# A change to a kernel

A Trainium2 kernel in raw Bass. Each change is traced through the code before it is run; then its result is given, and at the end why.

## The inputs

From the reference program:

~~~python
D_MODEL = 1024
BATCH = 1
SEQ = 256
DEPTH = 1
DEC_BATCH = 8
DEC_SEQ = 8
PAST_LEN = 2048
PAGE_SIZE = 128
MIX_WIDTH = D_MODEL
POOL_WIDTH = MIX_WIDTH // 2
GMLP_WIDTH = MIX_WIDTH - POOL_WIDTH
POOL_WINDOWS = (2, 4, 8, 16)
N_POOL_GROUPS = len(POOL_WINDOWS)
POOL_GROUP = POOL_WIDTH // N_POOL_GROUPS
POOL_HIST = max(POOL_WINDOWS) - 1
CHUNK = 128
N_GMLP_HEADS = 4
GMLP_HEAD = GMLP_WIDTH // N_GMLP_HEADS
IN_WIDTH = POOL_WIDTH + 2 * GMLP_WIDTH
N_EXPERT_GROUPS = 4
EXPERTS_PER_GROUP = 8
N_EXPERTS = N_EXPERT_GROUPS * EXPERTS_PER_GROUP
TOP_K_INNER = 2
D_EXPERT = D_MODEL // 2
PLE_DIM = 256
EPS = 1e-6
kernel_name = 'hybrid_pool_gmlp_hmoe_decode_step'
_drawn_inputs = setup_inputs
def setup_inputs(seed: int = 0) -> dict:
    key = jax.random.key(seed)
    ks = jax.random.split(key, 32)
    f = jnp.float32
    nrm = lambda k, shape, s: jax.random.normal(k, shape, f) * s
    gain = lambda k, shape: 1.0 + 0.05 * jax.random.normal(k, shape, f)
    return {
        'x_prompt': nrm(ks[0], (BATCH, SEQ, D_MODEL), 1.0),
        'x_sample': nrm(ks[1], (DEC_BATCH, DEC_SEQ, D_MODEL), 1.0),
        'state_pool': nrm(ks[2], (DEPTH, DEC_BATCH, POOL_HIST, POOL_WIDTH), 0.5),
        'p_prompt': nrm(ks[3], (DEPTH, BATCH, SEQ, PLE_DIM), 1.0),
        'p_sample': nrm(ks[4], (DEPTH, DEC_BATCH, DEC_SEQ, PLE_DIM), 1.0),
        'g_mix': gain(ks[5], (DEPTH, D_MODEL)),
        'w_in': nrm(ks[6], (DEPTH, D_MODEL, IN_WIDTH), D_MODEL ** -0.5),
        'w_pool': nrm(ks[7], (DEPTH, N_POOL_GROUPS, POOL_GROUP, POOL_GROUP), POOL_GROUP ** -0.5),
        'pool_scale': gain(ks[8], (DEPTH, POOL_WIDTH)),
        'g_v': gain(ks[9], (DEPTH, GMLP_WIDTH)),
        'b_v': nrm(ks[10], (DEPTH, GMLP_WIDTH), 0.02),
        'w_spatial': nrm(ks[11], (DEPTH, N_GMLP_HEADS, CHUNK, CHUNK), CHUNK ** -0.5),
        'b_spatial': gain(ks[12], (DEPTH, N_GMLP_HEADS, CHUNK)),
        'w_out': nrm(ks[13], (DEPTH, MIX_WIDTH, D_MODEL), MIX_WIDTH ** -0.5),
        'g_ffn': gain(ks[14], (DEPTH, D_MODEL)),
        'w_rg': nrm(ks[15], (DEPTH, D_MODEL, N_EXPERT_GROUPS), D_MODEL ** -0.5),
        'b_rg': nrm(ks[16], (DEPTH, N_EXPERT_GROUPS), 0.01),
        'w_re': nrm(ks[17], (DEPTH, D_MODEL, N_EXPERTS), D_MODEL ** -0.5),
        'b_re': nrm(ks[18], (DEPTH, N_EXPERTS), 0.01),
        'w_eg': nrm(ks[19], (DEPTH, N_EXPERTS, D_MODEL, D_EXPERT), D_MODEL ** -0.5),
        'w_eu': nrm(ks[20], (DEPTH, N_EXPERTS, D_MODEL, D_EXPERT), D_MODEL ** -0.5),
        'w_ed': nrm(ks[21], (DEPTH, N_EXPERTS, D_EXPERT, D_MODEL), D_EXPERT ** -0.5),
        'w_ple': nrm(ks[22], (DEPTH, PLE_DIM, D_MODEL), PLE_DIM ** -0.5),
        'g_ple': gain(ks[23], (DEPTH, D_MODEL)),
        'w_ple_gate': nrm(ks[24], (DEPTH, D_MODEL, D_MODEL), D_MODEL ** -0.5),
        'g_final': gain(ks[25], (D_MODEL,)),
    }
def setup_inputs(seed=0):
    import zlib
    import numpy as np
    out = dict(_drawn_inputs(seed))
    spreads = {}
    factors = {'b_v': 2.726, 'b_rg': 4.766, 'b_re': 5.126, 'g_ple': 7.73}
    for name, (base, spread) in spreads.items():
        noise = np.random.default_rng([zlib.crc32(name.encode()), seed]).standard_normal(out[name].shape)
        drawn = base * np.exp(spread * noise) if base else spread * noise
        out[name] = __import__('jax').numpy.asarray(drawn.astype(out[name].dtype))
    for name, factor in factors.items():
        out[name] = (out[name] * factor).astype(out[name].dtype)
    return out
~~~

## The kernel

This version passes the check below. Parts that the changes do not touch are left out, as marked.

~~~python
from contextlib import ExitStack
import numpy as np
import concourse.bass as bass
from concourse import mybir
from concourse.alu_op_type import AluOpType as ALU
ACT = mybir.ActivationFunctionType
AX = mybir.AxisListType
F32 = mybir.dt.float32
F32R = mybir.dt.float32r
BF16 = mybir.dt.bfloat16
I32 = mybir.dt.int32
U32 = mybir.dt.uint32
P = 128
D = 1024
KC = D // P
SEQ, DEC_B, DEC_L = 256, 8, 8
NS = DEC_B * DEC_L
NT = SEQ + NS
# ... lines 19 to 26 left out
NE = 32
# ... lines 28 to 30 left out
SLOTS = 48
PASSES = -(-NT // SLOTS)
HALF = 64
ODD_END = HALF + SLOTS
PAIRS = NE // 2
# ... lines 36 to 42 left out
ROUNDS = PAIRS + 1
HI_RING, LO_RING = 4, 3
NOWHERE = 4096.0
EMPTY = 1024
def need(eng, sem, value):
    if not (isinstance(value, int) and value <= 0):
        eng.wait_ge(sem, value)
# ... lines 50 to 56 left out
def build(nc, x_prompt, x_sample, state_pool, p_prompt, p_sample, g_mix, w_in, w_pool, pool_scale,
# ... lines 58 to 61 left out
    with ctx:
        ctx.enter_context(nc.allow_non_contiguous_dma(reason="small transposed weights"))
        def sem(name):
            return ctx.enter_context(nc.semaphore(name))
        hn_rows = nc.dram_tensor("hn_rows", (NT, D), F32, kind="Internal").ap()
        moe_rows, more_rows = (nc.dram_tensor(name, (2 * NT, D), F32, kind="Internal").ap()
# ... lines 68 to 76 left out
        def sb(name, shape, dt=F32, stack=ctx):
            return stack.enter_context(nc.sbuf_tensor(name, shape, dt))
        ring = sb("ring", [P, RING, MBLOCKS * BLOCK])
        h = sb("h", [P, TILES, D])
        ple = sb("ple", [P, TILES, D])
        with ExitStack() as early:
            w_ple_sb = sb("w_ple_sb", [P, 2, D], stack=early)
        lo_third = sb("lo_third", [P, SPLITS[0] * BLOCK], F32R)
        xg = sb("xg", [P, D])
        ident = sb("ident", [P, P])
        fold = sb("fold", [P, SLOTS])
        stat = sb("stat", [P, 16, TILES])
        cw = sb("cw", [P, 2, TILES])
        g_cols = sb("g_cols", [P, 3, KC])
        place = sb("place", [P, TILES, NE])
        tok = sb("tok", [P, TILES, 3], BF16)
        e_row = sb("e_row", [P, NE])
# ... lines 94 to 100 stand in the diff
            def sa(name, shape, dt=F32):
                return sb(name, shape, dt, mixer)
            perm = sa("perm", [P, TILES, KC, P])
            nT = sa("nT", [P, KC, TILES * P])
            mixT = sa("mixT", [P, KC, NT])
            vt = sa("vt", [P, TILES, W])
            g_row = sa("g_row", [P, D])
            wsT = sa("wsT", [P, NG, P])
            rt = sa("rt", [P, KC, NG + NE])
            cols = sa("cols", [P, 4 + 4 * 16 + 16 + 6 * TILES + 2 * TILES])
            b_row = sa("b_row", [P, NG + NE])
            bss_row = sa("bss", [1, NG * NS])
# ... lines 113 to 115 left out
        with ExitStack() as experts:
            hi_all = sb("hi", [P, HI_RING // 2 * sum(SPLITS) * BLOCK], F32R, experts)
            lo_pair = sb("lo", [P, 2, SPLITS[0] * BLOCK], F32R, experts)
            xr = sb("xr", [P, KC, 2, 2, HALF], F32R, experts)
            xz = sb("xz", [P, 2, P], F32, experts)
            h32 = sb("h32", [P, 4, P], F32, experts)
            hr = sb("hr", [P, 4, 2, HALF], F32R, experts)
            gu = sb("gu", [P, 2, 4, P], F32, experts)
            sg = sb("sg", [P, 4, SLOTS], F32, experts)
            yo = sb("yo", [P, D], F32, experts)
            comb = sb("comb", [P, NT], F32, experts)
# ... lines 127 to 153 left out
        root_row = late_row[:, 0:NT]
        diag = late_row[:, NT:NT + TILES * P].rearrange("p (t q) -> p t q", t=TILES)
        ones = late_row[:, NT + TILES * P:NT + (TILES + 1) * P]
# ... lines 157 to 172 left out
        n_sel = TILES * NE * HALF // 2
        memb = win_flat[:, 256:256 + TILES * NE // 2].bitcast(BF16).rearrange("p (t e) -> p t e", t=TILES)
        lg_all = win_flat[:, 320:320 + TILES * (NG + NE)].rearrange("p (t n) -> p t n", t=TILES)
        at = 1280
# ... lines 177 to 180 left out
        slot_no = win_flat[:, at:at + HALF // 2].bitcast(BF16)
# ... lines 182 to 193 left out
        top_u, g_u = take_t(8).bitcast(U32), take_t(8).bitcast(U32)
# ... lines 195 to 198 left out
        r_a, r_b = (em.rearrange("p t e -> p (t e)")[:, n * PAIRS:(n + 1) * PAIRS] for n in range(2))
        taken[0] += taken[0] % 2
        before, ones_b = low_ones[:, 0, :], low_ones[:, 1, :]
# ... lines 202 to 206 left out
        p_t = p_t[:, 0:2 * 4 * SLOTS].rearrange("p (g j s) -> p g j s", g=2, j=4)
# ... lines 208 to 210 left out
        def at_half(t, half):
            return slice(half * NS, half * NS + NS) if t == TILES - 1 else slice(0, P)
# ... lines 213 to 224 left out
        ident_s, const_s, pool_c = sem("ident_ready"), sem("consts_ready"), sem("pool_chain")
# ... lines 226 to 238 left out
        pooled, pl_s, pl_f = sem("pooled"), sem("pool_mixed"), sem("pool_scaled")
        sp_s, sp_f, wo_s, h_s = sem("spatial_done"), sem("gated"), sem("w_out_done"), sem("h_ready")
        b_in, lg_f, rinv_s = sem("router_bias_in"), sem("logits_read"), sem("inverse_roots")
        wo3_s, hg_row_s = sem("w_out_low_chunks_done"), sem("last_rows_gained")
        hn_out, hist_kept = sem("hn_stored"), sem("hist_kept")
        lg_s, ge_s, e2_s, memb_s, pos_s = (sem(n) for n in (
            "logits_done", "group_exp", "second_exp", "members_ready", "places_done"))
        ex_in, ex2_in = sem("group_shifted"), sem("second_shifted")
        iota_s, sel_r, idx_s, rows_r, most_r = (sem(n) for n in (
            "slot_numbers", "selection_ready", "slots_picked", "slot_rows_ready", "most_ready"))
        pads, turns = sem("pads_zeroed"), sem("pool_turns")
        pass_done, scattered = sem("pass_done"), sem("all_scattered")
# ... lines 251 to 257 stand in the diff
        zeroed, comb_r, comb_s, comb_f = (sem(n) for n in (
            "rows_zeroed", "weights_placed", "weights_turned", "weights_copied"))
        half_y, half_a, mixed_s = sem("half_y_copied"), sem("half_y_added"), sem("last_pair_mixed")
        passes_s, more_in, more_s, more_w = (sem(n) for n in (
            "passes_done", "more_rows_in", "more_rows_added", "last_weights_again"))
        turn_again, gain_again, more_c = sem("turned_again"), sem("gained_again"), sem("more_chain")
        moe_in = [[sem(f"moe_in{t}_{c}") for c in range(2)] for t in range(TILES)]
        gate_in, gl_in, gc_in = sem("gate_in"), sem("last_gain_in"), sem("gate_gain_in")
        h2_s, sq2, ms2, rt2, hg_s = (sem(n) for n in (
            "moe_added", "squares2", "mean_squares2", "roots2", "last_gained"))
        tr2, cp2, gt_s, sig_s, h3_s, y_s, out_s = (sem(n) for n in (
            "transposed2", "copied2", "gate_done", "sigmoid_done", "h_final", "y_ready", "y_stored"))
        block = ctx.enter_context(nc.Block())
        def load_busiest(eng):
            eng.wait_ge(most_r, 1)
            return eng.value_load(most[0:1, 0:1], min_val=0, max_val=NT)
        def over_pass(eng, one_pass, before_more, after_more):
            busiest = one_pass(0)
            with eng.If(busiest > SLOTS):
                before_more()
                with eng.Fori(1, PASSES) as q:
                    with eng.If(busiest > q * SLOTS):
                        one_pass(q)
                after_more()
        def over_rounds(eng, q, step):
            step(q * ROUNDS, 0, q, True, False)
            with eng.Fori(1, PAIRS) as i:
                step(q * ROUNDS + i, i, q, False, False)
            busiest = load_busiest(eng) if isinstance(q, int) else None
            step(q * ROUNDS + PAIRS, PAIRS, q, False, True)
# ... lines 288 to 290 left out
        def scattered_by(q, m):
            return (m if isinstance(q, int) else m - 1) * 16
# ... lines 293 to 297 left out
        def wait_for_buffer(eng, n, u, last, size):
# ... lines 299 to 301 left out
            elif not (isinstance(n, int) and n * UNITS + u < size):
                eng.wait_ge(unit_done, n * UNITS + u - size + 1)
        @block.sync
        def _(sp):
# ... lines 306 to 308 left out
            for c in range(2):
                ks = slice(c * KC // 2, (c + 1) * KC // 2)
# ... lines 311 to 334 left out
            def load_slots(n, i, slots, last=False):
                for slot in slots:
                    sp.wait_ge(unit_done, (n - 1) * UNITS + 2 * slot + 2)
                    kind, of_b = ((0, 0), (1, 0), (2, -1), (0, 1), (1, 1), (2, 0))[slot]
                    src = expert_w[kind][bass.ds(i * 2 + of_b, 1), :, :].rearrange("o p n -> (o p) n")
# ... lines 340 to 357 left out
            def first_pair():
                for slot, tenant, count, kind, e in ((1, v_s, TILES, 1, 0), (0, a_s, NG, 0, 0),
# ... lines 360 to 363 left out
                    if slot == 0:
                        store_mixer()
                        sp.wait_ge(const_s, 3)
                        for rows in (moe_rows, more_rows):
                            sp.dma_start(rows.rearrange("(j p) d -> p j d", p=P),
                                         xg[:, :].unsqueeze(1).to_broadcast([P, 2 * NT // P, D])).then_inc(zeroed, 16)
# ... lines 370 to 374 left out
            def one_pass(q):
                n = q * ROUNDS
                if isinstance(q, int):
                    first_pair()
                    load_slots(n + 1, 1, (0, 1))
                else:
                    load_slots(n, 0, (0, 1, 3, 4, 5))
                    load_slots(n + 1, 1, (0, 1, 2))
                with sp.Fori(1, PAIRS - 1) as i:
                    load_slots(n + i, i, (3, 4, 5))
                    load_slots(n + i + 1, i + 1, (0, 1, 2))
                load_slots(n + PAIRS - 1, PAIRS - 1, (3, 4, 5))
                busiest = load_busiest(sp) if isinstance(q, int) else None
# ... lines 388 to 394 stand in the diff
                    load_gate(1, gate_in)
                    load_rows(moe_rows, LAST_ORDER[2], moe_in[LAST_ORDER[2]])
                    load_gain(gl_in)
                return busiest
            def load_gate(s, done):
                sp.wait_ge(unit_done, UNITS * (PAIRS - 1) + 2 * (3 + s) + 2)
                sp.dma_start(ring[:, 3 + s, :], w_gate_v[:, 4 * D * s:4 * D * (s + 1)]).then_inc(done, 16)
            def load_gain(done):
                sp.wait_ge(unit_done, UNITS * PAIRS)
                sp.dma_start(ring[:, 5, 0:D], g_final.rearrange("(o d) -> o d", o=1).partition_broadcast(P).rearrange(
                    "q o d -> q (o d)")).then_inc(done, 16)
            def load_rows(rows, t, done):
                r = ROWS[t]
                for c in range(2):
                    sp.dma_start(ring[0:r, c, t * D:(t + 1) * D],
                                 rows[c * NT + t * P:c * NT + t * P + r, :]).then_inc(done[c], 16)
# ... lines 411 to 426 left out
            for half in range(2):
                cut = slice(half * BLOCK, (half + 1) * BLOCK)
# ... lines 429 to 435 left out
        def _(pool):
# ... lines 437 to 440 left out
            nc.gpsimd.memset(ones, 1.0).then_inc(const_s, 1)
# ... lines 442 to 444 left out
                               w_spatial[0].rearrange("h t s -> t h s")[0:DEC_L, :, 0:DEC_L]).then_inc(bd_in, 16)
            link(nc.gpsimd.memset(fold[:, :], 0.0))
            for base in (0, -HALF):
                link(nc.gpsimd.affine_select(out=fold[:, :], in_=fold[:, :], compare_op=ALU.not_equal,
                                             fill=1.0, base=base, pattern=[[-1, SLOTS]],
                                             channel_multiplier=1))
            link(nc.gpsimd.memset(xg[:, :], 0.0))
            link(nc.gpsimd.iota(e_row[:, :], [[1, NE]], base=0, channel_multiplier=0,
                                allow_small_or_imprecise_dtypes=True))
            for e in range(2):
                link(nc.gpsimd.iota(e_pair[e * HALF:(e + 1) * HALF, :], [[2, PAIRS]], base=e, channel_multiplier=0,
                                    allow_small_or_imprecise_dtypes=True))
            link(nc.gpsimd.iota(up_n, [[1, 16]], base=1, channel_multiplier=0,
                                allow_small_or_imprecise_dtypes=True))
            nc.gpsimd.memset(row_in[:, :], EMPTY).then_inc(const_s, 1)
            nc.gpsimd.memset(row_out[:, :], EMPTY).then_inc(const_s, 1)
            pool.wait_ge(row_in_s, 32)
            nc.gpsimd.tensor_copy(
                bss.rearrange("p (h b l) -> p h b l", h=NG, b=DEC_B),
                bsp[:, :, 0, 0:DEC_L].unsqueeze(2).to_broadcast([1, NG, DEC_B, DEC_L])).then_inc(bd_ready, 1)
            pool.wait_ge(wsp_f, 2)
            nc.gpsimd.affine_select(out=bd, in_=bd, compare_op=ALU.is_ge, fill=0.0, base=0,
                                    pattern=[[0, NG], [1, NS]], channel_multiplier=-1).then_inc(bd_ready, 1)
            nc.gpsimd.affine_select(out=wsT[:, :, :], in_=wsT[:, :, :], compare_op=ALU.is_ge, fill=0.0,
                                    base=0, pattern=[[0, NG], [1, P]],
                                    channel_multiplier=-1).then_inc(ws_masked, 1)
            pool.wait_ge(pooled, NG + 1)
            pool.wait_ge(hst_s, 1)
            link(nc.gpsimd.memset(ones_b, 1.0))
            link(nc.gpsimd.iota(tok_f[:, :, 0], [[0, TILES]], base=0, channel_multiplier=1,
                                allow_small_or_imprecise_dtypes=True))
            link(nc.gpsimd.iota(tok_f[:, :, 1], [[P, TILES]], base=-EMPTY, channel_multiplier=0,
                                allow_small_or_imprecise_dtypes=True))
            link(nc.gpsimd.tensor_copy(tok[:, :, 0:2], tok_f))
            nc.gpsimd.affine_select(out=before, in_=ones_b, compare_op=ALU.is_gt, fill=0.0, base=0,
                                    pattern=[[1, P]], channel_multiplier=-1).then_inc(const_s, 1)
            def slot_numbers():
                nc.gpsimd.iota(slot_no[:, 0:SLOTS], [[1, SLOTS]], base=0, channel_multiplier=0,
                               allow_small_or_imprecise_dtypes=True)
                nc.gpsimd.memset(slot_no[:, SLOTS:HALF], -NOWHERE).then_inc(iota_s, 1)
            def gather(x, i, q):
                need(pool, x_done, x)
                pool.sem_inc(turns, 1)
                nc.gpsimd.tensor_copy(cur[:, 0:1], row_in[:, bass.ds(i, 1)]).then_inc(cur_in, 1)
                pool.wait_ge(cur_in, q * PAIRS + i)
                pool.sem_inc(turns, 1)
                gather_rows()
            def gather_rows():
                nc.gpsimd.indirect_dma_start(
                    xg[0:ODD_END, :], None, hn_rows,
                    bass.IndirectOffsetOnAxis(cur[0:ODD_END, 0:1].bitcast(U32), 0),
# ... lines 496 to 510 stand in the diff
                    pool.sem_inc(turns, 1)
                if not last:
                    gather(n + 1, i + 1, q)
                if not first and not (last and isinstance(q, int)):
                    scatter(q, q * PAIRS + i - 1, i - 1)
            def zero(*bufs):
                for buf in bufs:
                    for c in range(buf.shape[1]):
                        last = nc.gpsimd.memset(buf[:, c], 0.0)
                last.then_inc(pads, 1)
            def one_pass(q):
                if isinstance(q, int):
                    t = TILES - 1
                    pool.wait_ge(h_s, TILES)
                    nc.gpsimd.tensor_tensor(hn_by_k[t], h[0:ROWS[t], t, :].rearrange("p (q k) -> p q k", k=KC),
                                            g_row[0:ROWS[t]].rearrange("p (q k) -> p q k", k=KC),
                                            ALU.mult).then_inc(hg_row_s, 1)
                    pool.wait_ge(lg_s, TILES)
                    pool.wait_ge(lg_f, TILES)
                slot_numbers()
                pool.wait_ge(hn_out, 16 * TILES)
                pool.wait_ge(zeroed, 32)
                need(pool, x_done, q * ROUNDS)
                pool.wait_ge(rows_r, 2 * q + 1)
                pool.sem_inc(turns, 1)
                gather_rows()
                if isinstance(q, int):
# ... lines 538 to 544 stand in the diff
                pool.sem_inc(turns, 1)
                return busiest
            over_pass(pool, one_pass, nothing, nothing)
            nc.gpsimd.memset(spare[:, 0:1], 0.0).then_inc(scattered, 1)
        @block.tensor
        def _(pe):
            mm = nc.tensor.matmul
            def tr(out, in_):
                k = in_.shape[0]
                return nc.tensor.transpose(out, in_, ident[0:k, 0:k])
            pe.wait_ge(ident_s, 1)
            def turn(t, r, bank):
                rows_t = h[0:r, t, :].rearrange("p (q k) -> p k q", k=KC)
# ... lines 558 to 572 left out
            def v_product(t, r):
                pe.wait_ge(nT_f, t + 1)
                for k in range(KC):
                    if t == 0 and k % (KC // 2) == 0:
                        pe.wait_ge(wv_in[k // (KC // 2)], 16)
                    for half in range(2 if t == TILES - 1 else 1):
                        cols_v = slice(half * W // 2, half * W // 2 + W // 2) if t == TILES - 1 else slice(0, W)
# ... lines 580 to 582 left out
            def a_product(g):
                for k in range(KC):
                    last = mm(ps[:, 4 + g, 0:NT], w_a[:, k, g * P:(g + 1) * P], nT[:, k, 0:NT],
                              start=k == 0, stop=k == KC - 1)
                last.then_inc(a_s, 1)
            def u_product(g):
                need(pe, a_f, g)
                for k in range(KC):
                    last = mm(ps[:, u_bank[g], 0:NT], w_u[:, k, g * P:(g + 1) * P], nT[:, k, 0:NT],
# ... lines 592 to 595 left out
            pe.wait_ge(const_s, 1)
# ... lines 597 to 659 left out
            for g in range(NG):
# ... lines 661 to 663 left out
                mm(ps[:, mix_bank[g], 0:NT], wpl[:, g, :], mixT[:, g, :], start=True, stop=True).then_inc(pl_s, 1)
# ... lines 665 to 698 left out
            def ple_product(n):
# ... lines 700 to 704 left out
                need(pe, ple_f, n - 1 if n > 3 else 0)
# ... lines 706 to 712 left out
            pe.wait_ge(const_s, 4)
# ... lines 714 to 721 left out
            def pick_slots(q, n):
                bank, pairs_n = ((FIRST_IDX, 1), (IDX, PAIRS))[n]
# ... lines 724 to 730 left out
            def turn_x(x):
                pe.wait_ge(x_gath, (x + 1) * 16)
                for k in range(KC):
                    last = tr(p_x[:, k // 4, (k % 4) * P:(k % 4) * P + ODD_END],
                              xg[0:ODD_END, k * P:(k + 1) * P])
                last.then_inc(x_done, 1)
            def multiply(n, u, first, last):
                pe.wait_ge(lo_ready, n * UNITS + u + 1)
                slot, e, down = u // 2, u // 6, u % 6 >= 4
                for b in range(UBLOCKS):
# ... lines 741 to 749 left out
                    cut = slice(b * BLOCK, (b + 1) * BLOCK)
# ... lines 751 to 757 left out
            def turn_hidden(x):
                if isinstance(x, int) and x == 0:
                    pe.wait_ge(ple_f, 6)
                pe.wait_ge(gu_copied, 2 * x + 2)
                need(pe, hr_ready, x)
# ... lines 763 to 766 left out
            def step(n, i, q, first, last):
                x = (q * PAIRS + i) * 2
                if not last:
                    pe.wait_ge(xr_ready, q * PAIRS + i + 1)
                for u in range(UNITS):
                    if not has(u, first, last):
                        continue
                    if u == 4:
                        pe.wait_ge(hr_ready, x)
                        if not last:
                            pe.wait_ge(y_added, x - 1)
                    if u == 10:
                        turn_x(n + 1)
                        pe.wait_ge(hr_ready, x + 1)
                        need(pe, y_added, x)
                    if isinstance(n, int) and n == 0 and u == 2:
# ... lines 783 to 788 left out
            def one_pass(q):
                pick_slots(q, 0)
                if isinstance(q, int):
# ... lines 792 to 796 left out
                if isinstance(q, int):
# ... lines 798 to 800 left out
                if isinstance(q, int):
# ... lines 802 to 810 left out
            def turn_weights():
                pe.wait_ge(rows_r, 2)
# ... lines 813 to 816 left out
            def mix_last(n, half):
                t = LAST_ORDER[n]
                if half == 0:
                    pe.wait_ge(y_added, 2 * PAIRS - 1)
                    pe.wait_ge(half_a, 1)
                else:
                    pe.wait_ge(y_added, 2 * PAIRS)
                mm(ps[0:ROWS[t], 2 * t + half, :], comb[0:ODD_END, t * P:t * P + ROWS[t]],
                   xg[0:ODD_END, half * BLOCK:(half + 1) * BLOCK], start=True, stop=True).then_inc(mixed_s, 1)
            def turn_rows(n):
# ... lines 827 to 829 left out
                need(pe, cp2, n)
# ... lines 831 to 853 left out
        def _(act):
# ... lines 855 to 871 left out
            for t, r in enumerate(ROWS):
# ... lines 873 to 875 left out
                for half in range(2 if t == TILES - 1 else 1):
                    cut = slice(half * W // 2, half * W // 2 + W // 2) if t == TILES - 1 else slice(0, W)
# ... lines 878 to 881 left out
                if t == 0:
                    act.wait_ge(rB_s, 1)
                    acti(root_row, ps[:, ROOT_ROW, 0:NT], ACT.Copy).then_inc(rB_f, 1)
# ... lines 885 to 896 left out
            for g in range(NG):
                act.wait_ge(pl_s, g + 1)
                acti(mixT[:, g, :], ps[:, mix_bank[g], 0:NT], ACT.Copy, scale=psc[:, g:g + 1]).then_inc(pl_f, 1)
# ... lines 900 to 921 left out
                     ACT.Copy).then_inc(ple_f, 1)
            def high_x(n):
                act.wait_ge(x_done, n + 1)
                for e in range(2):
                    last = acti(xr[:, :, e, 0, 0:SLOTS],
                                p_x.rearrange("p b (k s) -> p (b k) s", s=P)[:, :, e * HALF:e * HALF + SLOTS],
                                ACT.Copy)
                last.then_inc(xhi_done, 1)
            def copy_last_y(e, units, y):
                act.wait_ge(unit_done, units)
                mine, other = e * HALF, (1 - e) * HALF
                for half in range(2):
                    acti(xg[mine:mine + HALF, half * BLOCK:(half + 1) * BLOCK], y[other:other + HALF, half, :],
# ... lines 935 to 941 stand in the diff
            def high_w(n, i, q, u, first, last):
                if u % 2 == 0:
                    act.wait_ge(raw_in[u // 2], (q * PAIRS + i) * 16 + (0 if u == 4 else 16))
                elif last:
                    act.wait_ge(last_in, q * 16 + 16)
                wait_for_buffer(act, n, u, last, HI_RING)
                off = (u % 2) * UBLOCKS * BLOCK
                acti(hi(u), ring[:, u // 2, off:off + split(u)],
                     ACT.Copy).then_inc(hi_ready, counted(u, first, last))
            def copy_gu(n, x, u):
                c = (u % 6) // 2
                act.wait_ge(unit_done, n * UNITS + u + 1)
                if c == 0:
                    need(act, t_done, x)
                acti(gu[:, c, :, :].rearrange("p j q -> p q j"),
                     p_gu[:, c, :].rearrange("p (q j) -> p q j", j=4), ACT.Copy).then_inc(gu_copied, 1)
            def silu(x):
                act.wait_ge(t_done, x + 1)
                need(act, hr_ready, x)
                acti(sg[:, :, :], p_t[:, 0], ACT.Silu).then_inc(silu_done, 1)
            def step(n, i, q, first, last):
                x = (q * PAIRS + i) * 2
# ... lines 964 to 970 left out
                if isinstance(n, int) and n == 0:
# ... lines 972 to 985 left out
                    act.wait_ge(rows_r, 2)
                    act.wait_ge(comb_s, 1)
                    acti(comb[:, :], ps[:, IDX, 0:NT], ACT.Copy).then_inc(comb_f, 1)
# ... lines 989 to 993 left out
                if last and isinstance(n, int):
                    copy_last_y(0, (n - 1) * UNITS + 12, p_y)
                elif not first:
                    copy_y(q, q * PAIRS + i - 1, 0, (n - 1) * UNITS + 12, p_y)
                if not last and not (isinstance(n, int) and n == 0):
# ... lines 999 to 1012 left out
                if last and isinstance(n, int):
                    copy_last_y(1, n * UNITS + 6, p_last)
                elif not first:
                    copy_y(q, q * PAIRS + i - 1, 1, n * UNITS + 6, p_last if last else p_y)
# ... lines 1017 to 1035 left out
            def square_half(n, t, half):
                r, cut = ROWS[t], slice(half * BLOCK, (half + 1) * BLOCK)
# ... lines 1038 to 1061 left out
        def _(dve):
            V = nc.vector
            link = chain(dve, vec_c)
            def mean_square(t, r, col, done):
                return V.tensor_scalar(stat[0:r, col + 1, t], stat[0:r, col, t], 1.0 / D, EPS, ALU.mult, ALU.add
# ... lines 1067 to 1073 left out
            for t, r in enumerate(ROWS):
                if t == TILES - 1:
                    dve.wait_ge(sq, TILES)
                    mean_square(slice(0, TILES), P, 0, ms)
                dve.wait_ge(nT_s, t + 1)
                out, src = turned(t, r, 4 + 2 * (t % 2))
                V.tensor_tensor(out, src, g_mix_col.unsqueeze(2).to_broadcast([P, KC, r]), ALU.mult).then_inc(nT_f, 1)
# ... lines 1081 to 1084 left out
            for t in range(TILES):
                last = V.tensor_scalar(diag[:, t, :], ident[:, :], stat[:, 3, t:t + 1], None, ALU.mult)
            last.then_inc(diag_s, 1)
            dve.wait_ge(const_s, 3)
            for g in range(NG):
                last = V.tensor_scalar(inv_n[:, g, :], up_n, float(2 << g), None, ALU.min)
            link(last)
            link(V.reciprocal(inv_n, inv_n))
            def copy_a(g):
                dve.wait_ge(a_s, g + 1)
                sample = root_row[:, SEQ:NT]
                V.tensor_tensor(zp[:, g, :], ps[:, 4 + g, 0:SEQ], root_row[:, 0:SEQ], ALU.mult)
                V.tensor_tensor(a_new[:, g, :], ps[:, 4 + g, SEQ:NT], sample, ALU.mult)
                V.tensor_tensor(zs[:, g, :, HIST:EXT_B], ps[:, 4 + g, SEQ:NT].rearrange("p (b l) -> p b l", b=DEC_B),
                                sample.rearrange("p (b l) -> p b l", b=DEC_B), ALU.mult).then_inc(a_f, 1)
            def v_norm(t):
                r = ROWS[t]
                link(V.tensor_scalar(vt[0:r, t, :], vt[0:r, t, :], mv[0:r, t, 0:1], stat[0:r, 7, t:t + 1],
                                     ALU.subtract, ALU.mult))
                link(V.tensor_tensor(vt[0:r, t, :], vt[0:r, t, :], gv_row[0:r], ALU.mult))
                V.tensor_tensor(vt[0:r, t, :], vt[0:r, t, :], bv_row[0:r], ALU.add).then_inc(v_n, 1)
            for t, r in enumerate(ROWS):
# ... lines 1107 to 1109 left out
                V.tensor_scalar(stat[0:r, 5, t:t + 1], mv[0:r, t, 1:2], EPS, None, ALU.add).then_inc(v_ms, 1)
# ... lines 1111 to 1135 left out
            for w in range(NG):
                d, dst = 1 << w, win[:, w % 2]
                a = 2 * d - 1
                link(V.tensor_tensor(dst[:, w:NG, a:EXT], src[:, w:NG, a:EXT], src[:, w:NG, a - d:EXT - d],
                                     ALU.add))
                src = dst
            def pool_group(g):
                s = win[:, g % 2, g, :]
                V.scalar_tensor_tensor(out=mixT[:, g, 0:SEQ], in0=s[:, HIST:EXT_S], scalar=1.0 / (2 << g),
                                       in1=zp[:, g, :], op0=ALU.mult, op1=ALU.subtract)
                link(V.scalar_tensor_tensor(
                    out=mixT[:, g, SEQ:NT].rearrange("p (b l) -> p b l", b=DEC_B),
                    in0=s[:, EXT_S:EXT].rearrange("p (b n) -> p b n", b=DEC_B)[:, :, HIST:EXT_B],
                    scalar=1.0 / (2 << g), in1=zs[:, g, :, HIST:EXT_B], op0=ALU.mult, op1=ALU.subtract))
                link(V.tensor_tensor(mixT[:, g, 0:16], s[:, HIST:HIST + 16], inv_n[:, g, :], ALU.mult))
                V.tensor_tensor(mixT[:, g, 0:16], mixT[:, g, 0:16], zp[:, g, 0:16],
                                ALU.subtract).then_inc(pooled, 1)
            def scale_u(g):
                dve.wait_ge(u_s, g + 1)
                V.tensor_tensor(mixT[:, NG + g, :], ps[:, u_bank[g], 0:NT], root_row, ALU.mult).then_inc(u_m, 1)
            def gate_u(g):
                dve.wait_ge(u_f, g + 1)
                V.tensor_tensor(mixT[:, NG + g, 0:SEQ], mixT[:, NG + g, 0:SEQ],
                                ps[:, g // 2, (g % 2) * SEQ:(g % 2 + 1) * SEQ], ALU.mult)
                V.tensor_tensor(mixT[:, NG + g, SEQ:NT], mixT[:, NG + g, SEQ:NT],
                                ps[:, SP_SAMPLE, g * NS:(g + 1) * NS], ALU.mult).then_inc(sp_f, 1)
# ... lines 1162 to 1180 left out
            V.tensor_tensor(rt[:, :, :], rt[:, :, :], g_ffn_col.unsqueeze(2).to_broadcast([P, KC, NG + NE]),
                            ALU.mult).then_inc(rt_g, 1)
            dve.wait_ge(hst_out, 32)
            dve.wait_ge(g_row_in, 16)
            def add_mixed(t):
                r = ROWS[t]
                dve.wait_ge(wo_s, t + 1)
                if t < TILES - 1:
                    V.tensor_tensor(h[0:r, t, :].rearrange("p (b n) -> p b n", b=2),
                                    h[0:r, t, :].rearrange("p (b n) -> p b n", b=2),
                                    ps[0:r, h_bank[t]:h_bank[t] + 2, :], ALU.add).then_inc(h_s, 1)
                else:
                    V.tensor_tensor(h[0:r, t, 0:BLOCK], h[0:r, t, 0:BLOCK], ps[0:r, h_bank[t], :], ALU.add)
                    dve.wait_ge(half_f, 1)
                    V.tensor_tensor(h[0:r, t, BLOCK:D], h[0:r, t, BLOCK:D], h_half, ALU.add).then_inc(h_s, 1)
            def inverse_root(t):
                r = ROWS[t]
                dve.wait_ge(sq, TILES + t + 1)
                mean_square(slice(t, t + 1), r, 8, ms)
# ... lines 1200 to 1205 left out
            def read_logits(t):
                dve.wait_ge(lg_s, t + 1)
                r = ROWS[t]
                V.scalar_tensor_tensor(out=lg_all[0:r, t, :],
                                       in0=ps[0:r, LOGIT_ROWS, t * (NG + NE):(t + 1) * (NG + NE)],
                                       scalar=stat[0:r, 11, t:t + 1], in1=b_row[0:r, :],
                                       op0=ALU.mult, op1=ALU.add).then_inc(lg_f, 1)
            for t in range(TILES - 1):
                add_mixed(t)
                link(inverse_root(t))
                V.scalar_tensor_tensor(out=hn_by_k[t], in0=h[:, t, :].rearrange("p (q k) -> p q k", k=KC),
                                       scalar=stat[:, 11, t:t + 1],
                                       in1=g_row[:, :].rearrange("p (q k) -> p q k", k=KC),
                                       op0=ALU.mult, op1=ALU.mult).then_inc(normed, 1)
# ... lines 1220 to 1237 left out
            dve.wait_ge(const_s, 4)
# ... lines 1239 to 1249 left out
            link(V.tensor_scalar(pen, pen, -1.0, BIG, ALU.add, ALU.mult))
            for t in range(TILES):
                last = V.tensor_tensor(groups(em)[:, t], groups(le)[:, t],
                                       pen[:, t, :].unsqueeze(2).to_broadcast([P, NG, NE // NG]), ALU.add)
# ... lines 1254 to 1264 left out
            link(V.tensor_tensor(memb, oh1, oh2, ALU.add))
            V.memset(memb[NS:P, 2, :], 0.0).then_inc(memb_s, 1)
            dve.wait_ge(memb_s, 1)
            link(V.tensor_scalar(tmp, memb, -NOWHERE, NOWHERE, ALU.mult, ALU.add))
            link(V.tensor_copy(tok[:, :, 2:3], top_n[:, :, 1:2]))
            dve.wait_ge(pos_s, 1)
            link(V.tensor_tensor(place[:, :, :], tmp,
                                 ps[:, PLACES, 0:TILES * NE].rearrange("p (t e) -> p t e", t=TILES), ALU.add))
            def choose(a, b):
                n, two = 2 * (b - a), HALF // 2
                mine = slot_no.rearrange("p (s d) -> p s d", d=2).unsqueeze(1).to_broadcast([P, n, two, 2])
                for t in range(TILES):
                    last = V.tensor_tensor(
                        sel[:, t, 2 * a:2 * b, :].rearrange("p e (s d) -> p e s d", d=2), mine,
                        place_b[:, t, 2 * a:2 * b, :].unsqueeze(2).to_broadcast([P, n, two, 2]), ALU.is_equal)
                last.then_inc(sel_r, 1)
            def first_slots(q, step):
                dve.wait_ge(iota_s, q + 1)
                step(V.tensor_copy(place_b, place[:, :, :].unsqueeze(3).to_broadcast([P, TILES, NE, 2])))
                choose(0, 1)
                dve.wait_ge(idx_s, 2 * q + 1)
                step(V.tensor_scalar(r_a[:, 0:1], ps[:, FIRST_IDX, 0:1], float(EMPTY), None, ALU.add))
                V.tensor_tensor(cur[:, 0:1], r_a[:, 0:1], ps[:, FIRST_IDX, 1:2], ALU.add).then_inc(rows_r, 1)
            def all_slots(q, step):
                dve.wait_ge(idx_s, 2 * q + 2)
                out = ps[:, IDX, 0:3 * PAIRS].rearrange("p (i c) -> p i c", c=3)
                step(V.tensor_scalar(r_a, out[:, :, 0], float(EMPTY), None, ALU.add))
                step(V.tensor_tensor(r_a, r_a, out[:, :, 1], ALU.add))
                step(V.tensor_tensor(r_b, out[:, :, 2], e_pair[:, :], ALU.is_equal))
                V.tensor_copy(row_in[:, 0:PAIRS], r_a)
                V.scalar_tensor_tensor(out=row_out[:, 0:PAIRS], in0=r_b, scalar=float(NT), in1=r_a,
                                       op0=ALU.mult, op1=ALU.add).then_inc(rows_r, 1)
            first_slots(0, link)
            link(V.tensor_reduce(m_1[:, 0, :], ps[:, PLACES, TILES * NE:(TILES + 1) * NE], AX.X, ALU.max))
            V.tensor_copy(most[:, :], m_1[:, 0, :]).then_inc(most_r, 1)
            dve.wait_ge(most_r, 1)
            dve.wait_ge(ge_s, 1)
            link(V.tensor_reduce(s_g, grp_w, AX.X, ALU.add))
            dve.wait_ge(e2_s, 1)
            link(V.tensor_scalar(m_1, e_2, 1.0, None, ALU.add))
            link(V.tensor_tensor(m_1, m_1, s_g, ALU.mult))
            link(V.reciprocal(cw[:, 0, :], m_1.rearrange("p t o -> p (t o)")))
            link(V.tensor_tensor(cw[:, 1, :], cw[:, 0, :], e_2.rearrange("p t o -> p (t o)"), ALU.mult))
            def place_weights():
                n = 2 * PAIRS - 2
                for c, (out, one_hot) in enumerate(((both_w, oh1), (part_w, oh2))):
                    last = V.tensor_tensor(out, one_hot[:, :, n:n + 2],
                                           cw[:, c, :].unsqueeze(2).to_broadcast([P, TILES, 2]), ALU.mult)
                link(last)
                link(V.tensor_tensor(both_w, both_w, part_w, ALU.add))
                dve.wait_ge(sel_r, 2)
                for t in range(TILES):
                    last = V.tensor_tensor(comb_t[t].rearrange("p (e s) -> p e s", e=2), sel[:, t, n:n + 2, :],
                                           both_w[:, t, :].unsqueeze(2).to_broadcast([P, 2, HALF]), ALU.mult)
                last.then_inc(comb_r, 1)
            def low_x(x):
                dve.wait_ge(xhi_done, x + 1)
                src = p_x.rearrange("p b (k s) -> p (b k) s", s=P)
                for e in range(2):
                    cut = slice(e * HALF, e * HALF + SLOTS)
                    V.tensor_tensor(xr[:, :, e, 1, 0:SLOTS], src[:, :, cut],
                                    xr[:, :, e, 0, 0:SLOTS].bitcast(F32), ALU.subtract)
                    last = V.tensor_copy(xz[:, e, 0:SLOTS], src[:, KC - 1, cut])
                last.then_inc(xr_ready, 1)
            def add_y(x, e, out):
                dve.wait_ge(y_copied, x + 1)
                mine = slice(e * HALF, (e + 1) * HALF)
                y = yo[mine, :].rearrange("p (b n) -> p b n", b=2)
                V.tensor_tensor(y, out[mine, :, :], y, ALU.add).then_inc(y_added, 1)
            def add_last_y(e, out):
                mine = slice(e * HALF, (e + 1) * HALF)
                for half in range(2):
                    cut = slice(half * BLOCK, (half + 1) * BLOCK)
                    if half == 0:
                        dve.wait_ge(half_y, e + 1)
                    else:
                        dve.wait_ge(y_copied, 2 * PAIRS - 1 + e)
                    ins = V.tensor_tensor(xg[mine, cut], out[mine, half, :], xg[mine, cut], ALU.add)
                    if half == 0 and e == 1:
                        ins.then_inc(half_a, 1)
                    elif half == 1:
                        ins.then_inc(y_added, 1)
# ... lines 1347 to 1352 left out
            def hidden(x, units):
                dve.wait_ge(silu_done, x + 1)
                need(dve, unit_done, units)
                V.tensor_tensor(h32[:, :, 0:SLOTS], sg[:, :, :], p_t[:, 1], ALU.mult).then_inc(h_step, 1)
                dve.wait_ge(h_step, x * 2 + 1)
                V.tensor_copy(hr[:, :, 0, 0:SLOTS], h32[:, :, 0:SLOTS]).then_inc(h_step, 1)
                dve.wait_ge(h_step, x * 2 + 2)
                V.tensor_tensor(hr[:, :, 1, 0:SLOTS], h32[:, :, 0:SLOTS],
                                hr[:, :, 0, 0:SLOTS].bitcast(F32), ALU.subtract).then_inc(hr_ready, 1)
            def step(n, i, q, first, last):
                x = (q * PAIRS + i) * 2
# ... lines 1364 to 1366 left out
                if isinstance(n, int) and n == 0:
# ... lines 1368 to 1370 left out
                    choose(1, PAIRS)
# ... lines 1372 to 1378 left out
                elif not last:
                    low_x(q * PAIRS + i)
# ... lines 1381 to 1385 left out
                if last and isinstance(n, int):
# ... lines 1387 to 1398 left out
                if last and isinstance(n, int):
# ... lines 1400 to 1406 left out
            def one_pass(q):
                if not isinstance(q, int):
# ... lines 1409 to 1414 left out
                    step_q(V.tensor_scalar(place[:, :, :], place[:, :, :], float(-SLOTS), None, ALU.add))
                    first_slots(q, step_q)
                    choose(1, PAIRS)
                    all_slots(q, step_q)
                busiest = over_rounds(dve, q, step)
                if isinstance(q, int):
# ... lines 1421 to 1431 left out
            def add_rows(n, c):
                t = LAST_ORDER[n]
                r = ROWS[t]
                return V.scalar_tensor_tensor(out=h[0:r, t, :], in0=ring[0:r, c, t * D:(t + 1) * D],
                                              scalar=cw[0:r, c, t:t + 1], in1=h[0:r, t, :], op0=ALU.mult,
                                              op1=ALU.add)
# ... lines 1438 to 1440 left out
            def add_mixed_last(n):
                t = LAST_ORDER[n]
                r = ROWS[t]
                for half in range(2):
                    cut = slice(half * BLOCK, (half + 1) * BLOCK)
                    dve.wait_ge(mixed_s, 2 * n + half + 1)
                    last = V.tensor_tensor(h[0:r, t, cut], h[0:r, t, cut], ps[0:r, 2 * t + half, :], ALU.add)
                last.then_inc(h2_s, 1)
            def gain_turned(n):
                t = LAST_ORDER[n]
                r = ROWS[t]
                return V.tensor_tensor(nT[:, :, t * P:t * P + r],
                                       ps[:, 6:8, :].rearrange("p b (k s) -> p (b k) s", s=P)[:, :, 0:r],
                                       g_ple_col.unsqueeze(2).to_broadcast([P, KC, r]), ALU.mult)
# ... lines 1455 to 1468 left out
            def gate_scale(n):
# ... lines 1470 to 1472 left out
                V.tensor_scalar(stat[0:r, 1, t:t + 1], stat[0:r, 0, t:t + 1], 1.0 / D, EPS,
                                ALU.mult, ALU.add).then_inc(ms2, 1)
# ... lines 1475 to 1490 left out
            for n, t in enumerate(LAST_ORDER):
                r = ROWS[t]
                for half in range(2):
                    cut = slice(half * BLOCK, (half + 1) * BLOCK)
                    dve.wait_ge(sig_s, 2 * n + half + 1)
                    link(V.tensor_tensor(ple[0:r, t, cut], ple[0:r, t, cut], sig[t][0:r, cut], ALU.mult))
                    V.tensor_tensor(h[0:r, t, cut], h[0:r, t, cut], ple[0:r, t, cut], ALU.add).then_inc(h3_s, 1)
                    if n == TILES - 1:
                        dve.wait_ge(h3_s, 2 * n + half + 1)
                        V.tensor_tensor(ple[:, t, cut], h[:, t, cut], g_last[:, cut], ALU.mult).then_inc(hg_s, 1)
                if n < TILES - 1:
                    dve.wait_ge(sq2, TILES + n + 1)
                    V.tensor_scalar(stat[0:r, 9, t:t + 1], stat[0:r, 8, t:t + 1], 1.0 / D, EPS,
                                    ALU.mult, ALU.add).then_inc(ms2, 1)
                    dve.wait_ge(rt2, TILES + n + 1)
                    link(V.reciprocal(stat[0:r, 11, t:t + 1], stat[0:r, 10, t:t + 1]))
                    V.scalar_tensor_tensor(out=ple[0:r, t, :], in0=h[0:r, t, :], scalar=stat[0:r, 11, t:t + 1],
                                           in1=g_last[0:r], op0=ALU.mult, op1=ALU.mult).then_inc(y_s, 1)
                else:
                    dve.wait_ge(sq2, TILES + n + 2)
                    link(V.tensor_tensor(stat[:, 8, t:t + 1], stat[:, 8, t:t + 1], stat[:, 12, t:t + 1], ALU.add))
                    V.tensor_scalar(stat[:, 9, t:t + 1], stat[:, 8, t:t + 1], 1.0 / D, EPS,
                                    ALU.mult, ALU.add).then_inc(ms2, 1)
# ... lines 1514 to 1516 left out
                    for half in range(2):
                        cut = slice(half * BLOCK, (half + 1) * BLOCK)
                        V.tensor_scalar(ple[:, t, cut], ple[:, t, cut], stat[:, 11, t:t + 1], None,
                                        ALU.mult).then_inc(y_s, 1)
# ... lines 1521 to 1539 left out
~~~

## The check

Each version is built for the chip and then run in the instruction-level simulator with its race detector on. The run must end, and the outputs must be finite and agree with the reference within bounds. A version can fail by a data race, a semaphore race, a deadlock, NaN or inf, wrong values, a read of memory that it has not written, or a refusal by the build. The simulator fills memory that was never written with NaN and refuses most reads of bytes that still belong to an earlier tile.

## Change 1, to the kernel above

~~~diff
--- before.py
+++ after.py
@@ -94,7 +94,7 @@
         e_pair = sb("e_pair", [P, PAIRS])
         row_in = sb("row_in", [P, PAIRS + 1], I32)
         row_out = sb("row_out", [P, PAIRS + 1], I32)
-        cur = sb("cur", [P, 2], I32)
+        cur = sb("cur", [P, 3], I32)
         most = sb("most", [P, 1], I32)
         spare = sb("spare", [1, 2])
         with ExitStack() as mixer:
@@ -251,7 +251,8 @@
         hi_ready, lo_ready, unit_done = sem("hi_ready"), sem("lo_ready"), sem("unit_done")
         gu_copied, t_done, silu_done, h_step, hr_ready = (sem(n) for n in (
             "gate_up_copied", "gate_up_transposed", "silu_done", "hidden_step", "hidden_ready"))
-        y_copied, y_added, y_scat = sem("y_copied"), sem("y_added"), sem("y_scattered")
+        y_copied, y_added = sem("y_copied"), sem("y_added")
+        y_scat = [sem(f"y{e}_scattered") for e in range(2)]
         cur_in, cur_out, x_gath = sem("gather_rows_set"), sem("scatter_rows_set"), sem("x_gathered")
         x_done, xhi_done, xr_ready = sem("x_transposed"), sem("x_high"), sem("x_ready")
         scale2, half_f = sem("gate_scale"), sem("half_copied")
@@ -388,7 +389,8 @@
                 load_slots(n + PAIRS, PAIRS, (2,), last=True)
                 if isinstance(q, int):
                     sp.wait_ge(unit_done, UNITS * (PAIRS - 1) + 4)
-                    sp.wait_ge(y_scat, 16 * (PAIRS - 1))
+                    for e in range(2):
+                        sp.wait_ge(y_scat[e], 16 * (PAIRS - 1))
                     load_rows(moe_rows, LAST_ORDER[0], moe_in[LAST_ORDER[0]])
                     load_gate(0, gate_in)
                     load_rows(moe_rows, LAST_ORDER[1], moe_in[LAST_ORDER[1]])
@@ -496,15 +498,19 @@
                     bounds_check=NT - 1, oob_is_err=False).then_inc(x_gath, 16)
             def scatter(q, m, i):
                 rows = moe_rows if isinstance(q, int) else more_rows
-                need(pool, y_scat, scattered_by(q, m))
-                pool.sem_inc(turns, 1)
-                nc.gpsimd.tensor_copy(cur[:, 1:2], row_out[:, bass.ds(i, 1)]).then_inc(cur_out, 1)
-                pool.wait_ge(cur_out, m + 1 if isinstance(q, int) else m)
-                pool.wait_ge(y_added, m * 2 + 2)
-                pool.sem_inc(turns, 1)
-                nc.gpsimd.indirect_dma_start(
-                    rows, bass.IndirectOffsetOnAxis(cur[0:ODD_END, 1:2].bitcast(U32), 0), yo[0:ODD_END, :], None,
-                    bounds_check=2 * NT - 1, oob_is_err=False).then_inc(y_scat, 16)
+                copies = 2 * (m if isinstance(q, int) else m - 1)
+                for e in range(2):
+                    mine = slice(e * HALF, e * HALF + SLOTS)
+                    need(pool, y_scat[e], scattered_by(q, m))
+                    pool.sem_inc(turns, 1)
+                    nc.gpsimd.tensor_copy(cur[0:SLOTS, 1 + e:2 + e],
+                                          row_out[mine, bass.ds(i, 1)]).then_inc(cur_out, 1)
+                    pool.wait_ge(cur_out, copies + e + 1)
+                    pool.wait_ge(y_added, m * 2 + e + 1)
+                    pool.sem_inc(turns, 1)
+                    nc.gpsimd.indirect_dma_start(
+                        rows, bass.IndirectOffsetOnAxis(cur[0:SLOTS, 1 + e:2 + e].bitcast(U32), 0), yo[mine, :], None,
+                        bounds_check=2 * NT - 1, oob_is_err=False).then_inc(y_scat[e], 16)
             def step(n, i, q, first, last):
                 if first:
                     pool.wait_ge(rows_r, 2 * q + 2)
@@ -538,7 +544,8 @@
                     zero(xr[:, :, :, :, SLOTS:HALF].bitcast(F32), xz[:, :, SLOTS:P],
                          h32[:, :, SLOTS:P], hr[:, :, :, SLOTS:HALF].bitcast(F32))
                 busiest = over_rounds(pool, q, step)
-                pool.wait_ge(y_scat, (q + 1) * (16 * PAIRS) - 16)
+                for e in range(2):
+                    pool.wait_ge(y_scat[e], (q + 1) * (16 * PAIRS) - 16)
                 pool.sem_inc(turns, 1)
                 nc.gpsimd.memset(spare[:, 0:1], 0.0).then_inc(pass_done, 1)
                 pool.wait_ge(pass_done, q + 1)
@@ -935,7 +942,7 @@
                          ACT.Copy).then_inc((half_y, y_copied)[half], 1)
             def copy_y(q, m, e, units, y):
                 act.wait_ge(unit_done, units)
-                need(act, y_scat, scattered_by(q, m))
+                need(act, y_scat[e], scattered_by(q, m))
                 mine, other = e * HALF, (1 - e) * HALF
                 acti(yo[mine:mine + HALF, :].rearrange("p (b n) -> p b n", b=2),
                      y[other:other + HALF, :, :], ACT.Copy).then_inc(y_copied, 1)
~~~

### Trace

1. Hunks in order.
 - `cur` grows from [P, 2] to [P, 3] I32, 4 bytes more per partition.
 - `y_scat` becomes two semaphores.
 - SP waits for both at 16*(PAIRS-1) before `load_rows`.
 - `scatter` becomes two 48-row indirect DMAs. They use `cur[0:SLOTS, 1+e]` and `yo[mine]`, with new counts on `cur_out`, `y_added` and `y_scat[e]`.
 - Pool's end-of-pass wait covers both semaphores.
 - ACT's `copy_y` waits on `y_scat[e]`.

2. Space and names. Some allocations are left out, so no total can be formed, but growth is 4 bytes before padding. One semaphore is added. Every printed use of `y_scat` is now indexed. Uses in left-out lines cannot be judged.

3. Constants. `HALF + SLOTS` gives ODD_END = 112. `NE // 2` gives PAIRS = 16 and `-(-320 // 48)` gives PASSES = 7. For e=0, `mine` is 0:48; for e=1 it is 64:112. The old DMA covered 0:112, including the gap 48:64. Do the gap rows matter? `slot_no[:, SLOTS:HALF]` is -NOWHERE, so no token picks a gap slot. The gap entries carried EMPTY-based rows of at least 1024, above `bounds_check=2 * NT - 1` = 639. Dropping them loses nothing.

4. The Pool copy. `cur[0:SLOTS, 1 + e:2 + e]` receives `row_out[mine, bass.ds(i, 1)]`. For e=1 the input starts at partition 64 and the output at 0, with 48 partitions each, both in SBUF and both int32. Starts 0 and 64 are quadrant starts, and ACT's `yo[mine...]` from `y[other...]` already shifts between those halves. Is a shifted Pool copy exposed to the cores not being ordered? The Trainium skill's GPSIMD page says a Pool reader of partitions that another core wrote in the preceding Pool instruction needs a semaphore wait. Here `row_out` was last written by DVE in `all_slots`, and Pool holds `rows_r >= 2 * q + 2` at the first step, so no Pool producer is just ahead. The reader of `cur` is the DMA, behind `pool.wait_ge(cur_out, copies + e + 1)`.

5. `cur_out` in pass 0. Scatter runs for i = 1..15, so m = 0..14; `last and isinstance(q, int)` excludes m = 15.
 - m=0: copies=0, waits 1 and 2.
 - m=7: copies=14, waits 15 and 16.
 - m=14: copies=28, waits 29 and 30. Total 30.
 Pass q=1 begins at m = 16 with copies = 2*(16-1) = 30, waits 31 and 32. It runs to m=31, copies=60, waits 61 and 62. Pass q=2 starts at m=32 with copies=62, waits 63 and 64. Each wait equals the number of copies issued so far. Only Pool increments this semaphore.

6. `y_scat[e]`. `scattered_by` gives m*16 in pass 0.
 - m=0: 0, nothing in flight.
 - m=1: 16, DMA m=0 of that e complete.
 - m=14: 224. Total 15*16 = 240.
 Pass 1's m=16 asks (16-1)*16 = 240, matching. The last of pass 1, m=31, asks 480 and the total becomes 496. The end wait is 256-16 = 240 for q=0 and 512-16 = 496 for q=1. Could partial increments of two DMAs meet one wait? Scatter m of an e is issued only after its predecessor's full count, and the two halves have separate semaphores. At most one DMA per semaphore is in flight, so each multiple of 16 has one meaning.

7. Reuse of `cur`. Column 1+e is rewritten for m+1 only after `need(pool, y_scat[e], ...)` shows that DMA m of the same e is done. The e=1 copy writes column 2 while DMA e=0 may read column 1: different bytes. `gather` writes column 0. No overlap arises.

8. `y_added`. The new waits are 2m+1 and 2m+2; DVE's `add_y(x, e, out)` increments once per half, with x = 2*pair + e in the wait arithmetic. For m=0 the first DMA goes at value 1, when only rows 0:64 of `yo` are final. Does DMA e=0 then read rows still changing? It reads `yo[0:48]`, whereas the e=1 add writes `yo[64:128]`. Pass 0 ends with two increments from `add_last_y` (the `half == 1` branch), making 32; m=16 then asks 33 and 34. The order of the calls to `add_y` is partly in left-out lines, but `dve.wait_ge(y_copied, x + 1)` and PE's `y_added, x - 1` waits use the same sequence, e=0 before e=1.

9. ACT against the scatter. `copy_y(q, m, e, ...)` overwrites `yo[mine:mine + HALF]`. For m=1, e=0 it waits `y_scat[0] >= 16`, when DMA m=0, e=0 has finished reading 0:48. DMA e=1 may still run but reads 64:112, which ACT's e=0 copy leaves alone. The e=1 copy waits on `y_scat[1]`. Each half keeps its guard.

10. Does the new order form a cycle? Pool at m waits for `y_added` 2m+1, which needs ACT's copy of (m, e=0), which needs `y_scat[0] >= 16m`. That came from scatter m-1, issued earlier on Pool. The e=1 chain is alike. In `step`, `gather(n + 1, i + 1, q)` still precedes the scatter, so the next x is not held behind it. At m=1 the chain is y_scat[0]=16, copy, y_added=3, DMA. No wait points forward.

11. DRAM writes. Previously each scatter waited for the preceding one. Now e=0 and e=1 of a pair can be in flight together, and (m+1, e=0) can start while (m, e=1) runs. The DMA page of the Trainium skill says two DMAs on one queue are unordered and that duplicate destinations lose data. Can two name the same row? `row_out` is `r_b * NT + r_a`, with r_a the token and r_b set when column 2, the second-choice expert, equals this expert. A token's two distinct experts produce token and NT+token. Across experts the in-range rows are disjoint. In later passes each (token, expert) has one place, and `place` falls by SLOTS, so rows stay unique. EMPTY gives 1024 or 1344, both skipped. The real bytes never overlap. Whether the race detector takes an indirect write by its rows or as the whole tensor is not shown; this is the remaining doubt.

12. Offsets and data. Offset k in `cur[0:48, 2]` is `row_out[64 + k, i]`, and source row k is `yo[64 + k]`. Pairing by position yields the right destination. The offset AP starts at partition 0 while the data starts at 64; the Trainium skill does not say that the two must share a start.

13. Readers of the rows. Zero fill of both DRAM tensors is held by `zeroed >= 32` before pass 0's first gather. SP's `load_rows(moe_rows, ...)` waits for 240 on both semaphores, so all 30 DMAs have landed. Pool's `pass_done` and `scattered` follow waits on both semaphores, covering the extra passes. The last pair of pass 0 still bypasses scatter through `xg`.

14. Dynamic arithmetic. `2 * (m - 1)` with a register expression has the same form as `2 * q + 1` in `rows_r`. `bass.ds(i, 1)` reaches column 15 of 17.

15. Weighing. No count, buffer or operand fault was found. The riskiest new access is the concurrent pair of indirect writes to `moe_rows`; their rows are kept apart by `scalar=float(NT), in1=r_a` and unique token-expert membership. The forecast is a pass, with a conservative race report on that tensor the main alternative.

Verdict before the run: it passes the check (chance of passing: 79 in 100).

### Result

The version failed with a data race.

~~~text
RaceCondition: Serialization hazard (Pool instruction with Q7 core 4 reading SBUF partitions 64-79 then Pool instruction with Q7 core 0 reading SBUF partitions 64-79): the earlier instruction completes at semaphore $211 >= 48 and engine Pool has only waited for $211 >= 32 when the current instruction issues; two Q7 cores both reading, or both writing, the same 16 SBUF partitions at the same time can corrupt data and hang the Pool engine (seen on trn2 hardware). Make the Pool engine wait for the earlier instruction's completion before it issues the current one.
Earlier instruction:
I-494 :  PL DMACopy out=[dt.float32@xg_set:[[1024, 112], [1, 1024]]] in=[dt.float32@hn_rows_set:[[1024, 320], [1, 1024]], dt.uint32@cur_set:[[3, 112], [1, 1]], R[Pool_val_319_492]] queue=qPoolDynamic mode=Copy oob_is_err=False cce_op=AluOpType.bypass single_packet=False ant_dge_precooked=False  update:S[x_gathered]+=16
Current instruction:
I-518 :  PL TensorCopy out=[dt.int32@cur_set+2:[[3, 48], [1, 1]]] in=[dt.int32@row_out_set:R[Pool_tmp_523][[17, 48], [1, 1]]]  update:S[scatter_rows_set]++1
~~~

## Trying a fix

The message sets two Pool reads of partitions 64-79 against each other. The earlier one, I-494, is the gather of `gather_rows`: it reads offsets `cur[0:ODD_END, 0:1]` from partition 0, so core 4 takes 64-79. The current one, I-518, is change 1's e=1 copy, input `row_out[mine, ...]`: cores count from the operand's start 64, so core 0 takes 64-79. In the step n=1, `gather(n + 1, i + 1, q)` issues gather x=2, complete at (2+1)*16 = 48; then `scatter` starts, while Pool has waited only for 32. The old copy started at partition 0, so its cores matched the gather's. A repair has to put completion of the newest gather before the shifted copy: (n+2)*16 in a step that gathered, (n+1)*16 in a last step. A wait in `step` needs no extra buffer and keeps both halves' scatters.

~~~diff
--- before.py
+++ after.py
@@ -519,4 +519,5 @@
                     gather(n + 1, i + 1, q)
                 if not first and not (last and isinstance(q, int)):
+                    pool.wait_ge(x_gath, (n + 1 if last else n + 2) * 16)
                     scatter(q, q * PAIRS + i - 1, i - 1)
             def zero(*bufs):
~~~

Each pass issues 17 gathers, so the waited counts are exactly those issued and only DMA completion is needed: no cycle. The shifted copy is itself waited for through `cur_out` before any later Pool read, and the e=0 scatter's offsets occupy cores 0-2 on partitions 0-47. The remaining risk is a fault hidden so far, in the e=1 DMA with offsets at 0 and data at 64, or between concurrent indirect writes to `moe_rows`; that keeps the chance moderate. Chance of passing: 66 in 100.

The patched version failed with a data race.

~~~text
RaceCondition: Serialization hazard (Pool instruction with Q7 core 4 reading SBUF partitions 64-79 then Pool instruction with Q7 core 0 reading SBUF partitions 64-79): the earlier instruction completes at semaphore $207 >= 16 and engine Pool has only waited for $207 >= 0 when the current instruction issues; two Q7 cores both reading, or both writing, the same 16 SBUF partitions at the same time can corrupt data and hang the Pool engine (seen on trn2 hardware). Make the Pool engine wait for the earlier instruction's completion before it issues the current one.
Earlier instruction:
[cut]
~~~

### A second try, on top of the first

The gather hazard no longer shows: the semaphore is now $207 instead of $211, so another fault that the first one hid appears. The message is cut before it names either instruction. $207 is likely `y_scat[0]`: it stands four behind `x_gath` in the order of the `sem(...)` lines, and 16 is the completion of one DMA. Pool would then have issued the e=0 indirect DMA of m=0, whose `need(pool, y_scat, ...)` asked 0, and gone on to the e=1 copy, where core 0 reads `row_out` partitions 64-79. The check evidently counts core 4 on those partitions for that DMA, although its offsets are only 48 rows. Change 1's loop, copy then DMA per half, sets this off. A repair has to keep every indirect DMA out of flight while the shifted copy runs: wait for both older scatters, make both copies, wait for them, then issue both DMAs. This needs no buffer.

~~~diff
--- before.py
+++ after.py
@@ -501,10 +501,13 @@
                 copies = 2 * (m if isinstance(q, int) else m - 1)
                 for e in range(2):
+                    need(pool, y_scat[e], scattered_by(q, m))
+                for e in range(2):
                     mine = slice(e * HALF, e * HALF + SLOTS)
-                    need(pool, y_scat[e], scattered_by(q, m))
                     pool.sem_inc(turns, 1)
                     nc.gpsimd.tensor_copy(cur[0:SLOTS, 1 + e:2 + e],
                                           row_out[mine, bass.ds(i, 1)]).then_inc(cur_out, 1)
-                    pool.wait_ge(cur_out, copies + e + 1)
+                pool.wait_ge(cur_out, copies + 2)
+                for e in range(2):
+                    mine = slice(e * HALF, e * HALF + SLOTS)
                     pool.wait_ge(y_added, m * 2 + e + 1)
                     pool.sem_inc(turns, 1)
~~~

Before the shifted copy, Pool now holds the newest gather's count and both older scatters' counts, and the new scatters come after `cur_out` reaches copies + 2, so no indirect DMA is in flight beside it. The older scatters were issued earlier, so no cycle forms. Open risks are the e=1 DMA, whose data start at 64 beside the e=0 DMA, and the overlap of the two indirect writes to `moe_rows`; neither has been reached yet. Chance of passing: 66 in 100.

The patched version passed the check.

The pass agrees with both hazards being ordered away; it was not run on a chip. "A repair has to" is too strong in both tries: a copy whose input starts at partition 0, as before change 1, would also avoid the mismatch. Reading $207 as the e=0 scatter remains an inference. The first forecast's "cores 0-2" for that DMA does not fit it. The patch adds more order than needed: the e=0 copy also waits for the newest gather and `y_scat[1]`, giving up overlap between pairs.

## Why change 1 failed

The deciding rule is the message's: two Q7 cores must not both read the same 16 partitions unordered, and cores are counted from the operand's start. The GPSIMD page of the Trainium skill adds that consecutive Pool instructions are no barrier between the cores. Before change 1, `cur[:, 1:2]` and `row_out[:, bass.ds(i, 1)]` both started at partition 0, so an unfinished gather needed no wait.

The second run shows that the gather was one partner of the shifted copy and not the only one. The likely second partner is the e=0 scatter, just issued in the same loop; `need(pool, y_scat[e], ...)` looks back at older scatters and orders nothing after the new one. If that reading is right, the check gives an indirect DMA more partitions than its 48 offset rows, and a short offset list is no protection. The shifted copy therefore needs each Pool instruction ahead of it that reads its input's partitions with other cores finished, or an input whose start maps the blocks alike. The hazard is real on trn2: by the message it can corrupt data and hang the Pool engine.

The trace in hindsight. Step 4 went wrong. It saw that "the input starts at partition 64 and the output at 0", then asked only about a stale read: "`row_out` was last written by DVE". It assumed that two readers cannot conflict and did not map cores for the Pool instructions in front. ACT's shifts between halves, cited there, say nothing about Q7 cores.

Step 7 set the e=1 copy beside DMA e=0 and compared only bytes: "different bytes". That was the place to ask which cores each uses. Step 10 had noticed that `gather(n + 1, i + 1, q)` precedes the scatter, but tested it only for a cycle.

Step 15's "No count, buffer or operand fault was found" falls with step 4. Step 11's doubt about the two scatters of one pair did not come true: the patched version still issues both without a completion wait between them. It no longer lets (m+1, e=0) start while (m, e=1) runs.

To carry over. When a Pool operand's start partition changes, map partitions to Q7 cores from the new start for it and for every Pool instruction not yet waited for, indirect DMAs included, even those with a short offset list. Check read against read and write against write, as well as read against write.
